# A change to a kernel

A Trainium2 kernel in raw Bass for eight cores. Each change is traced through the code before it is run; then its result is given, and at the end why.

## The inputs

From the reference program:

~~~python
D_MODEL = 1024
BATCH = 8
SEQ = 8192
DEPTH = 2
DEC_BATCH = 8
DEC_SEQ = 4096
PAST_LEN = 128
ATT_GROUPS = ((128, 1), (512, 4), (2048, 16))
ATT_HEADS = 8
ATT_HEAD_DIM = 64
ATT_GROUP_WIDTH = ATT_HEADS * ATT_HEAD_DIM
ATT_QKV_WIDTH = len(ATT_GROUPS) * 3 * ATT_GROUP_WIDTH
ROPE_DIM = ATT_HEAD_DIM // 4
ROPE_THETA = 500000.0
MLSTM_HEADS = 4
MLSTM_QK_DIM = D_MODEL // (2 * MLSTM_HEADS)
MLSTM_V_DIM = D_MODEL // MLSTM_HEADS
MLSTM_CHUNK = 128
MLSTM_IN_WIDTH = 2 * MLSTM_HEADS * MLSTM_QK_DIM + 2 * MLSTM_HEADS * MLSTM_V_DIM + 4 * MLSTM_HEADS
FFN_HIDDEN = int(math.ceil(8 * D_MODEL / 3 / 256)) * 256
N_MIXERS = 2
RMS_EPS = 1e-6
kernel_name = "hybrid_dilated_attn_mlstm_encoder"
def setup_inputs(seed: int = 0) -> dict:
    key = jax.random.key(seed)
    ks = iter(jax.random.split(key, 40))
    nrm = lambda shape, s=1.0: s * jax.random.normal(next(ks), shape, jnp.float32)
    dense = lambda fi, fo, s=1.0: nrm((fi, fo), s * fi ** -0.5)
    gain = lambda n: 1.0 + nrm((n,), 0.02)
    H = MLSTM_HEADS
    b_gates = jnp.concatenate([nrm((H,), 0.1), 3.0 + nrm((H,), 0.5), nrm((H,), 0.1), 3.0 + nrm((H,), 0.5)])
    return {
        "x_prompt": nrm((BATCH, SEQ, D_MODEL)),
        "x_sample": nrm((DEC_BATCH, DEC_SEQ, D_MODEL)),
        "c_prompt": nrm((BATCH, D_MODEL)),
        "c_sample": nrm((DEC_BATCH, D_MODEL)),
        "l0_ada_w": dense(D_MODEL, 6 * D_MODEL, 0.5),
        "l0_ada_b": nrm((6 * D_MODEL,), 0.02),
        "l0_norm1": gain(D_MODEL),
        "l0_attn_w_qkv": dense(D_MODEL, ATT_QKV_WIDTH),
        "l0_attn_w_o": dense(ATT_GROUP_WIDTH, D_MODEL),
        "l0_norm2": gain(D_MODEL),
        "l0_ffn_w_gu": dense(D_MODEL, 2 * FFN_HIDDEN),
        "l0_ffn_w_down": dense(FFN_HIDDEN, D_MODEL),
        "l1_ada_w": dense(D_MODEL, 6 * D_MODEL, 0.5),
        "l1_ada_b": nrm((6 * D_MODEL,), 0.02),
        "l1_norm1": gain(D_MODEL),
        "l1_mlstm_w_in": dense(D_MODEL, MLSTM_IN_WIDTH),
        "l1_mlstm_b_gates": b_gates,
        "l1_mlstm_head_norm": gain(MLSTM_HEADS * MLSTM_V_DIM),
        "l1_mlstm_w_out": dense(MLSTM_HEADS * MLSTM_V_DIM, D_MODEL),
        "l1_norm2": gain(D_MODEL),
        "l1_ffn_w_gu": dense(D_MODEL, 2 * FFN_HIDDEN),
        "l1_ffn_w_down": dense(FFN_HIDDEN, D_MODEL),
        "final_norm": gain(D_MODEL),
    }
~~~

## The kernel

This version passes the check below. Parts that the changes do not touch are left out, as marked.

~~~python
import numpy as np
from contextlib import ExitStack
import concourse.bass as bass
import concourse.mybir as mybir
from concourse.bass_utils import run_bass_kernel_spmd
F32 = mybir.dt.float32
BF16 = mybir.dt.bfloat16
AF = mybir.ActivationFunctionType
ALU = mybir.AluOpType
D = 1024
NK = 8
TT = 512
# ... lines 13 to 27 left out
class V:
    __slots__ = ("ap", "dep")
    def __init__(self, ap, dep):
        self.ap = ap
        self.dep = dep
# ... lines 33 to 41 left out
def _deps_of(xs):
    out = []
    for x in xs:
        if x is None or isinstance(x, (int, float)):
# ... lines 46 to 68 left out
class Prog:
    CE = ("pe", "act", "dve", "pool")
    ALLE = ("pe", "act", "dve", "pool", "sp")
    def __init__(self, nc):
# ... lines 73 to 75 left out
        self.cnt = {e: 0 for e in self.CE}
# ... lines 77 to 79 left out
        for q, n in (("sp", 28), ("pool", 20), ("act", 2)):
# ... lines 81 to 115 left out
    def blocker(self, rec):
        for d in rec.deps:
            mine = None
            for r, w in d.pend:
                if r is rec:
# ... lines 121 to 124 left out
            if mine is not None:
                return mine
        return None
    def emit(self, rec):
        if rec.done:
            return
        while True:
            b = self.blocker(rec)
            if b is None:
# ... lines 134 to 136 left out
        for d in rec.deps:
            d.pend = [x for x in d.pend if x[0] is not rec]
# ... lines 139 to 153 left out
    def run(self, threads):
# ... lines 155 to 157 left out
        live = [x for x in live if x[1] is not END]
        while live:
# ... lines 160 to 166 left out
            for r in q:
# ... lines 168 to 172 left out
                if self.blocker(r) is not None:
# ... lines 174 to 178 left out
                if best is None or t < bt:
                    best, bt = r, t
            if hit is not None:
# ... lines 182 to 184 left out
            for x in live:
# ... lines 186 to 199 left out
                if best is None or t < bt:
                    best, bt = x, t
            if step is None:
                if best is None:
# ... lines 204 to 207 left out
                assert best is not None, "nothing can go on"
# ... lines 209 to 213 left out
            if step[1] is END:
                live.remove(step)
    def _waits(self, eng, reads, writes, is_dma):
        need = {}
        def add(tok):
# ... lines 219 to 221 left out
        for d in reads:
            if d.w is not None:
                add(d.w)
        for d in writes:
            if d.w is not None and not (eng == "pe" and d.w[2] == "pe"):
                add(d.w)
            for k, (v_, e_) in d.r.items():
                if eng == "pe" and e_ == eng:
                    continue
                add((k, v_, e_))
# ... lines 232 to 264 left out
    def dma(self, q, out, in_, more=(), turn=False, after=(), gates=()):
        reads = [d for d in (in_.dep, *more) if not d.const]
        writes = [out.dep, *gates]
        dur = 0.55 if q == "pool" else 0.1
        after = list(after)
        self.later(q, lambda: self._dma(q, out, in_, reads, writes, dur, turn, after), reads, writes + after, dur)
# ... lines 271 to 308 left out
    def flush(self):
        nc = self.nc
        with nc.Block() as block:
            regs = {"pe": block.tensor, "act": block.scalar, "dve": block.vector,
                    "pool": block.gpsimd, "sp": block.sync}
            for e in self.ALLE:
# ... lines 315 to 318 left out
                def body(engine, ops=ops):
                    for waits, fn, sem, inc in ops:
                        for k, v_ in waits:
                            engine.wait_ge(k, v_)
                        if fn is not None:
                            fn(engine).then_inc(sem, inc)
                regs[e](body)
    def act(self, out, in_, func, bias=None, scale=None, accum_out=None):
        kw = {}
        if bias is not None:
            kw["bias"] = _ap(bias)
        if scale is not None:
            kw["scale"] = _ap(scale)
        if accum_out is not None:
            kw["accum_out"] = _ap(accum_out)
        o, i = out.ap, in_.ap
        self.op("act", lambda e: e.activation(out=o, in_=i, func=func, **kw),
                [in_, bias, scale], [out, accum_out],
                0.2 + 0.82e-3 * _n(in_) + (0.19 if accum_out is not None else 0))
    def tt(self, eng, out, in0, in1, op, also=()):
        o, a, b = out.ap, in0.ap, in1.ap
        self.op(eng, lambda e: e.tensor_tensor(out=o, in0=a, in1=b, op=op), [in0, in1] + list(also), [out],
                self.cost(eng, out, in0, in1))
# ... lines 342 to 347 left out
    def ts(self, eng, out, in0, s1, op0, s2=None, op1=None):
        o, a = out.ap, in0.ap
        s1a, s2a = _ap(s1), _ap(s2)
        if op1 is None:
# ... lines 352 to 392 left out
class Phase:
    def __init__(self, P, name):
        self.P = P
# ... lines 396 to 401 left out
    def sb(self, shape, dt):
        self.n += 1
        h = self.es.enter_context(self.nc.sbuf_tensor(f"{self.name}_s{self.n}", list(shape), dt))
        return Tile(h)
# ... lines 406 to 409 left out
    def __exit__(self, et, ev, tb):
        if et is None:
# ... lines 412 to 423 left out
    def sb(self, shape, dt):
        n = (2 if dt == F32 else 1)
        for k in shape[1:]:
            n *= k
        ap = self.h[0:shape[0], self.o:self.o + n]
        self.o += (n + 31) // 32 * 32
        assert self.o <= self.h.shape[1]
        if dt == F32:
            ap = ap.bitcast(F32)
        if len(shape) == 3:
            ap = ap.rearrange("p (a b) -> p a b", a=shape[1])
        return Tile(ap)
class Ring:
    def __init__(self, items):
        self.items = items
        self.i = 0
    def peek(self):
        return self.items[self.i % len(self.items)]
    def next(self):
        x = self.items[self.i % len(self.items)]
        self.i = (self.i + 1) % len(self.items)
        return x
def rws(r0, n, d):
    return slice(r0, r0 + d * (n - 1) + 1, d)
# ... lines 448 to 472 left out
def build(S0, S1):
    nc = bass.Bass("TRN2", target_bir_lowering=False)
    T = S0 + S1
    NT = T // TT
    NJ = T // 128
    SEG = ((0, S0), (S0, S1))
    def seg_of_row(r0):
        return 0 if r0 < S0 else 1
# ... lines 481 to 521 left out
    P = Prog(nc)
# ... lines 523 to 531 left out
    def load_w(ph, wd, ncols, nk=NK, c0=0, k0=0):
# ... lines 533 to 540 left out
    def load_row(t, l, s, which):
        for hf in range(2):
            P.dma("sp", t[:, hf * 512:(hf + 1) * 512],
                  V(MOD[l][s:s + 1, which * D + hf * 512: which * D + (hf + 1) * 512].to_broadcast([128, 512]),
                    dMOD[l][which * 2 + hf]))
    def load_vrow(t, idx):
        P.dma("sp", t[:], V(vrow_d[0:1, idx * D:(idx + 1) * D].to_broadcast([128, D]), dIN))
    class Ada:
# ... lines 549 to 554 left out
        def load(self, l, cb):
            aap, adep = self.aw.next()
            br, gr = self.br.next(), self.gr.next()
            which = cb // 4
            P.dma("sp", V(aap, adep), V(adaw_d[l][:, cb * 256:(cb + 1) * 256].rearrange("(k p) f -> p k f", p=128), dIN))
            o = 5 * D + 6 * D * l + cb * 256
            P.dma("sp", br[:], V(vrow_d[:, o:o + 256], dIN))
            if which in (1, 4):
                o = (2 * l + (which == 4)) * D + (cb % 4) * 256
                P.dma("sp", gr[:], V(vrow_d[:, o:o + 256], dIN))
            return aap, adep, br, gr
        def gen(self, l, cbs):
            nxt = self.load(l, cbs[0])
            for i, cb in enumerate(cbs):
# ... lines 569 to 577 left out
                P.tt("dve", mr[:], V(pap, pr), br[:], ALU.add)
                if cb // 4 in (1, 4):
                    P.stt(mr[:], mr[:], 1.0, gr[:], ALU.add, ALU.mult)
                P.dma("pool", V(MOD[l][:, cb * 256:(cb + 1) * 256], dMOD[l][cb // 2]), mr[:])
    class Norm:
        def __init__(self, ph, rstd, nx=3, nh=2, ntmp=2):
# ... lines 584 to 593 left out
        def stats(self, x):
# ... lines 595 to 600 left out
            else:
                P.ts("dve", ss[:, 0:1], ss[:, 0:1], 1.0 / D, ALU.mult, EPS, ALU.add)
                P.tt("pool", ss[:, 1:2], ss[:, 0:1], nhalf[:], ALU.pow)
            return tmp, ss
        def go(self, x, out, dep):
# ... lines 606 to 608 left out
            P.tt("dve", h[:], tmp[:], self.sh[:], ALU.add)
            P.dma("sp", V(out, dep), h[:], turn=True)
    class ResAdd:
        def __init__(self, ring):
            self.t_r = ring
        def go(self, x, ps, row):
            t = self.t_r.next()
            P.tt("dve", t[:], V(ps.h[:].rearrange("p b f -> p (b f)"), ps), row[:], ALU.mult)
            P.tt("dve", x[:], x[:], t[:], ALU.add)
# ... lines 618 to 624 left out
    def all_pieces():
        out = []
        for s, (soff, S) in enumerate(SEG):
            for b in range(S // BLK[s]):
# ... lines 629 to 636 left out
                ablk[s, b] = sum(x[5] for x in ps)
# ... lines 638 to 642 left out
    class A2:
        def __init__(self, ph, s_, o, pc, nb, npe=3):
# ... lines 645 to 656 left out
        def deps(self, g, r0, n, d):
            return dQ[g][r0 // 128:(r0 + d * (n - 1)) // 128 + 1]
        def issue_loads(self, pc):
# ... lines 660 to 667 left out
            P.dma("sp", qT[:, :, 0:nq * 128], V(QKV[g][rws(rq, 128 * nq, d), 0:512], dIN),
                  self.deps(g, rq, 128 * nq, d), turn=True)
            def kv(r, n, i, u, half):
                dep = self.deps(g, r, n, d)
                c = u * 128 + (64 if half == 1 else 0)
                P.dma("sp", V(kT.h[:, :, c:c + n], kT.deps[i]), V(QKV[g][rws(r, n, d), 512:1024], dIN), dep, turn=True)
                if half is None:
                    P.dma("sp", V(v.h[:, u:u + n // 128, :], v.deps[i]),
                          V(QKV[g][rws(r, n, d), 1024:1544].rearrange("(i p) c -> p i c", p=128), dIN), dep)
                else:
                    P.dma("sp", V(v.h[half * 64:half * 64 + 64, u, :], v.deps[i]), V(QKV[g][rws(r, n, d), 1024:1544], dIN), dep)
# ... lines 679 to 698 left out
        def prep(self, pieces, made, more):
            for i, pc in enumerate(pieces):
                yield lambda: self.npv >= i - self.nb + 1
                if made is not None:
# ... lines 703 to 749 left out
        def pv(self, pieces):
            for i, pc in enumerate(pieces):
# ... lines 752 to 758 left out
                for n in range(nq):
# ... lines 760 to 762 left out
                    for hv in range(2):
# ... lines 764 to 766 left out
                        for hh in range(4):
                            h = 4 * hv + hh
# ... lines 769 to 774 left out
                        P.copy("act", osb[:, hv, :], o[:, 0:260])
# ... lines 776 to 780 left out
                    self.free.add(two[0][2])
                    if n == nq - 1:
                        self.free.add(two[1][2])
# ... lines 784 to 796 left out
    with Phase(P, "a") as ph:
        P.dma("sp", cT[:], V(cT_d.rearrange("p (k s) -> p k s", s=2), dIN))
# ... lines 799 to 814 left out
        for _ in range(2):
# ... lines 816 to 829 left out
        def ld(t):
            x = nm.x_r.next()
            cs = cs_r.next()
            P.dma("sp", x[:], V(xin[t * 128:(t + 1) * 128, :], dIN))
            P.dma("sp", cs[:], V(rope_d[t * 128:(t + 1) * 128, :], dIN))
            xs[t] = (x, cs)
        cnt = {"prep": 0, "main": 0, "ada": 0}
        def prep():
            for t in range(NJ):
                yield lambda: cnt["main"] >= t - 1
# ... lines 840 to 850 left out
        def main():
            for t in range(NJ):
# ... lines 853 to 856 left out
                for g in range(3):
# ... lines 858 to 875 left out
                    for c, e, op in ((0, 8, ALU.subtract), (8, 0, ALU.add)):
# ... lines 877 to 885 left out
                cnt["main"] = t + 1
# ... lines 887 to 891 left out
        def prep_after():
            yield lambda: cnt["ada"] >= 1
            yield from prep()
        pieces = all_pieces()
        def attend():
            yield lambda: cnt["ada"] == 2 and cnt["main"] >= 4
            cnt["att"] = 1
            old = [t for _, t in awt]
            cv = Carve(pre)
            for k in range(4):
                t = cv.sb([128, D], BF16)
                P.dma("pool", t[:], V(wo_d[k * 128:(k + 1) * 128, :], dIN), after=old)
                wo_t.append(t)
            mem_gu(0, 0, cv)
            load_gu(0, 0, old)
        cnt["att"] = 0
        P.run([prep_after(), ada_all(), attend(),
               *a2.threads(pieces, lambda r: cnt["att"] and cnt["main"] > r // 128, lambda: cnt["main"] < NJ), main()])
        pieces = pieces[a2.n:]
    for v_ in dOG.values():
        v_.clear()
    def f1_phase(l, reg):
        fa = l == 0
        nkc = 4 if fa else 8
        XI = xin if fa else XB
        wdt = None
        with Phase(P, f"f1_{l}") as ph:
            wot = wo_t if fa else wout_t
            if fa:
                mems = [None, ph, ph, ph]
            else:
                cpre = Carve(pre)
                mems = [None, cpre, ph, ph]
            nm = Norm(ph, "pow", nx=2, nh=2, ntmp=1)
            for q in range(1, 4):
# ... lines 927 to 934 stand in the diff
            ab_r = Ring([ph.ps([128, TT], F32) for _ in range(4)])
# ... lines 936 to 942 stand in the diff
                tord = list(range(NT))
            else:
                hng = cpre.sb([128, D], F32)
                P.dma("sp", hng[:], V(hn_d, dIN))
                P.ts("dve", hng[:], hng[:], 0.5, ALU.mult)
                og_r = Ring([[ph.sb([128, D], F32) for _ in range(2)] for _ in range(1)])
                s4_r = Ring([ph.sb([128, 8], F32) for _ in range(2)])
                chain = Chain(ph, Ring([ph.ps([128, 4, 128], F32)]), Ring([ph.ps([128, 1, 512], F32)]),
                              Ring([ph.ps([128, 1, 512], F32)]), 1)
                chain.rings(ph, 3)
                chain.room = lambda n: cnt["y"] >= n - 1
                chain.save(False)
                sides = chain.threads([(1, 0), (1, 1)], True, HEAD)
                tord = list(range(S0 // TT - 1, -1, -1)) + list(range(NT - 1, S0 // TT - 1, -1))
            jord = [tt * 4 + jj for tt in tord for jj in (range(4) if fa else range(3, -1, -1))]
            xs = {}
            yts = {}
            hx = {}
            ctx = {}
            gate = {}
            def ld(n):
                j = jord[n]
                og = og_r.next()
                r = slice(j * 128, (j + 1) * 128)
                more, gates = (), ()
                if fa:
                    b = blk_of(j * 128)
                    if b not in gate:
                        gate[b] = Dep()
                        more, gates = dOG[b], [gate[b]]
                    else:
                        more = [gate[b]]
                for t_, src in zip(og, OG if fa else (HF, SO)):
                    P.dma("sp", t_[:], V(src[r, :], dIN), more, gates=gates)
                    if gates:
                        more, gates = [gate[b]], ()
                xs[n] = og
            def mix_a(og, ytm, n):
                P.tt("dve", og[0][:], og[0][:], og[1][:], ALU.add)
                P.tt("dve", og[0][:], og[0][:], og[2][:], ALU.add)
                rd = rd_r.next()
                a3 = og[0].h[:].rearrange("p (h c) -> p h c", c=65)
                P.recip(V(rd.h[:].unsqueeze(2), rd), V(a3[:, :, 64:65], og[0]))
                P.tt("dve", V(ytm.h[:].rearrange("p (h c) -> p h c", c=64), ytm), V(a3[:, :, 0:64], og[0]),
                     V(bcast(rd.h[:], 64), rd), ALU.mult)
            def mix_b(og, ytm, n):
                hf, so = og
                s4 = s4_r.next()
                h4 = hf.h[:].rearrange("p (h c) -> p h c", h=4)
                if n >= HEAD:
                    P.tt("dve", V(h4, hf), V(h4, hf), chain.outs.pop(n)[:, :, 0:256], ALU.add)
                P.act(so[:], so[:], AF.Tanh, scale=0.5)
                for h in range(4):
                    P.act(ytm[:, h * 256:(h + 1) * 256], hf[:, h * 256:(h + 1) * 256], AF.Square, accum_out=s4[:, h:h + 1])
                P.stt(so[:], so[:], 1.0, hng[:], ALU.add, ALU.mult)
                P.ts("dve", s4[:, 0:4], s4[:, 0:4], 1.0 / 256, ALU.mult, EPS, ALU.add)
                P.tt("pool", s4[:, 4:8], s4[:, 0:4], V(nhalf.h[:].to_broadcast([128, 4]), nhalf), ALU.pow)
                for h in range(4):
                    hs_ = slice(h * 256, (h + 1) * 256)
# ... lines 1002 to 1008 stand in the diff
                    yield lambda: cnt["y"] >= n - len(og_r.items) + 1
                    if fa:
                        yield lambda: ablk[blk_of(jord[n] * 128)] == 0
                    ld(n)
            def mixer():
                for n in range(NJ):
                    yield lambda: n in xs and (fa or n < HEAD or n in chain.outs) and cnt["r"] >= n - 1
                    og = xs.pop(n)
                    ytm = ytm_r.next()
                    yT = yT_r.next()
                    (mix_a if fa else mix_b)(og, ytm, n)
                    P.dma("sp", yT[:], ytm[:], turn=True)
                    yts[n] = yT
                    cnt["y"] = n + 1
            def front():
                for n in range(NJ):
                    j = jord[n]
                    yield lambda: n in yts and cnt["h"] >= n - 1
                    s = seg_of_row(j * 128)
                    if n == 0 or s != seg_of_row(jord[n - 1] * 128):
                        load_row(gt1, l, s, 2)
                    yT = yts.pop(n)
                    x = nm.x_r.next()
                    P.dma("sp", x[:], V(XI[j * 128:(j + 1) * 128, :], dIN))
                    for hf in range(2):
                        yield [yT] + wot, [pso_r]
                        pso = pso_r.next()
                        for c0 in range(0, nkc, 4):
                            if c0:
                                yield [yT] + wot, [pso]
                            P.mm([(pso.h[:], yT.h[:, c, :], wot[c].h[:, hf * 512:(hf + 1) * 512],
                                   c == 0, c == nkc - 1) for c in range(c0, c0 + 4)], [yT] + wot, [pso])
                        t = nm.tmp_r.next()
                        cols = slice(hf * 512, (hf + 1) * 512)
                        P.tt("dve", t[:, cols], pso[:], gt1[:, cols], ALU.mult)
                        P.tt("dve", x[:, cols], x[:, cols], t[:, cols], ALU.add)
# ... lines 1045 to 1047 left out
            def norm():
                for n in range(NJ):
                    j = jord[n]
                    tt, jj = j // 4, j % 4
                    yield lambda: cnt["r"] > n and cnt["main"] >= n // 4 - 1
# ... lines 1053 to 1057 left out
                    hT = ctx[tt]
                    nm.go(hx.pop(n), hT.h[:, :, jj * 128:(jj + 1) * 128], hT.deps[jj])
                    cnt["h"] = n + 1
            def unit(tt, jf):
                hT = ctx[tt]
                q = [b > jf for b in JQ].index(True) - 1
                c = (jf - JQ[q]) * 128
                wq_ = wgq[l][q]
                w = hT.deps + wq_
                pab = []
                easy = not fa or a2.npv >= a2.n
                sa = sa_r.next()
                for o in (0, 1):
                    yield w, [ab_r]
                    dst = ab_r.next()
                    pab.append(dst)
                    for k0 in (0, 4):
                        if k0:
                            yield w, [dst]
                        P.mm([(dst.h[:], wq_[k].h[:, o, c:c + 128], hT.h[:, k, :], k == 0, k == NK - 1)
                              for k in range(k0, k0 + 4)], w, [dst])
                    if o == 0:
                        if easy:
                            P.act(sa[:], dst[:], AF.Silu)
                        else:
                            P.act(sa[:], dst[:], AF.Tanh, scale=0.5)
                            P.stt(sa[:], sa[:], 1.0, dst[:], ALU.add, ALU.mult)
                mt = mt_r.next()
                if easy:
                    P.tt("dve", mt[:], sa[:], pab[1][:], ALU.mult)
                else:
                    P.stt(mt[:], sa[:], 0.5, pab[1][:], ALU.mult, ALU.mult)
                P.dma("pool", V(MT[jf * 128:(jf + 1) * 128, tt * TT:(tt + 1) * TT], Dep()), mt[:])
            def main():
                for i in range(0, NT):
                    if i == 0:
                        for q in range(4):
                            for e in range(2):
                                yield lambda: cnt["h"] >= 4 * e + 4
                                for jf in range(JQ[q], JQ[q + 1]):
                                    yield from unit(tord[e], jf)
                                if q == 3:
                                    cnt["main"] = e + 1
                    elif i > 1:
                        yield lambda: cnt["h"] >= 4 * i + 4
                        for jf in range(NJF):
                            yield from unit(tord[i], jf)
                        cnt["main"] = i + 1
            def down():
                yield lambda: a2.npv >= a2.n
                cv = Carve(reg)
                old = a2.all_deps()
                for k in range(NJF):
                    t = cv.sb([128, D], BF16)
                    P.dma("pool", t[:], V(wdn_d[l][k * 128:(k + 1) * 128, :], dIN), after=old)
                    wdt.append(t)
            def down_head():
                yield lambda: cnt["r"] == NJ
                cv = Carve(reg)
                for k in range(8):
                    t = cv.sb([128, D], BF16)
                    P.dma("pool", t[:], V(wdn_d[l][k * 128:(k + 1) * 128, :], dIN), after=wot)
                    wdt.append(t)
            cnt["r"] = 0
            wdt = []
            if fa:
                sides.append(down())
            else:
                sides.append(down_head())
            P.run([weights(), loader(), norm(), front(), mixer()] + sides + [main()])
        return wdt
    def f2_phase(l, last, extra=None, wdt=None, wnext=None):
        with Phase(P, f"f2_{l}") as ph:
            many = 1
            if len(wdt) < NJF:
                k0 = len(wdt)
                many = 3
                wdt = wdt + load_w(Carve(reg, k0 * D), wdn_d[l], D, nk=NJF - k0, k0=k0)
            mT_r = Ring([Parts(ph.sb([128, NJF, TT], BF16).h, 4) for _ in range(2)])
# ... lines 1137 to 1142 left out
            threads = [] if extra is None else [extra(ph, cnt)]
# ... lines 1144 to 1155 left out
            def ldm(tt):
                mT = mT_r.next()
                src = MT[:, tt * TT:(tt + 1) * TT].rearrange("(j p) t -> p j t", p=128)
                for q in range(4):
                    P.dma("sp", V(mT.h[:, JQ[q]:JQ[q + 1], :], mT.deps[q]), V(src[:, JQ[q]:JQ[q + 1], :], dIN))
                mts[tt] = mT
            ldm(0)
            def post(j, x):
# ... lines 1164 to 1166 left out
                P.ts("dve", ss[:, 0:1], ss[:, 0:1], 1.0 / D, ALU.mult, EPS, ALU.add)
                P.tt("pool", ss[:, 1:2], ss[:, 0:1], nhalf[:], ALU.pow)
                P.stt(o[:], x[:], ss[:, 1:2], gfin[:], ALU.mult, ALU.mult)
                r0 = j * 128
                dst = yp[r0:r0 + 128, :] if r0 < S0 else ys[r0 - S0:r0 - S0 + 128, :]
                P.dma("pool", V(dst, Dep()), o[:])
            def start(j):
# ... lines 1174 to 1179 left out
                P.dma("sp", x[:], V(XA[j * 128:(j + 1) * 128, :], dIN))
# ... lines 1181 to 1206 left out
            def main():
# ... lines 1208 to 1219 left out
                    for hf in range(2):
                        for q in range(4):
                            yield need(it, JQ[q], JQ[q + 1]), [it[2]]
                            part(it, hf, JQ[q], JQ[q + 1])
                    finish(it)
                    cnt["j"] = j + 1
            def other():
                yield lambda: cnt["j"] >= 8
                wnext()
            if wnext is not None:
                threads.append(other())
            if not last:
                threads.append(normer())
            P.run(threads + [main()])
    def ada1(ph, cnt):
        aw = [ph.sb([128, 8, 256], F32) for _ in range(2)]
        ada = Ada(ph, [(t.h[:], t) for t in aw], [ph.ps([128, 512], F32)])
        def g():
            yield from ada.gen(1, list(range(8)))
            cnt["ada"] = 1
            yield from ada.gen(1, list(range(8, 24)))
        return g()
    class Held:
        def __init__(self, q, k, v, kT, gd, deps):
            self.q, self.k, self.v, self.kT, self.gd = q, k, v, kT, gd
            self.qd, self.kd, self.vd, self.kTd, self.gdd = deps
        def g(self, c0, c1):
            return V(self.gd[:, c0:c1], self.gdd)
    class Chain:
        def __init__(self, ph, s_, u_, c_, hp):
            self.hp = hp
            self.chat = [ph.sb([128, 257], F32) for _ in range(4)]
            self.cbf = [ph.sb([128, 257], BF16) for _ in range(4)]
            self.at_r = Ring([ph.sb([128, 4, 128], BF16) for _ in range(2)])
            self.u_r = Ring([ph.sb([128, 4, 257], F32) for _ in range(2)])
            self.rr_r = Ring([ph.sb([128, 8], F32) for _ in range(2)])
            self.s_, self.u_, self.c_ = s_, u_, c_
            self.outs = {}
            self.sum = None
            self.room = lambda n: True
            self.begin = lambda: True
        def rings(self, ph, nb):
            self.qT_r = Ring([ph.sb([128, 4, 128], BF16) for _ in range(nb)])
            self.k_r = Ring([ph.sb([128, 512], BF16) for _ in range(nb)])
            self.v_r = Ring([ph.sb([128, 1028], BF16) for _ in range(nb)])
            self.gd_r = Ring([ph.sb([128, 16], F32) for _ in range(nb + 1)])
            self.kT_r = Ring([ph.sb([128, 4, 128], BF16) for _ in range(nb)])
        def save(self, out):
            for h in range(4):
                for buf, st in ((self.chat[h], ST), (self.cbf[h], SB)):
                    d = V(st[:, h * 257:(h + 1) * 257], Dep())
                    if out:
                        P.dma("pool", d, buf[:])
                    else:
                        P.dma("sp", buf[:], d)
        def threads(self, jobs, loads=None, skip=0, stop=None):
            self.ns = self.nu = skip
            self.held = {}
            self.ats = {}
            ch = []
            for dr, s in jobs:
                soff, S = SEG[s]
                order = list(range(S // 128)) if dr == 0 else list(range(S // 128 - 1, -1, -1))
                ch += [(dr, i == 0, soff + j * 128) for i, j in enumerate(order)]
            self.skip, self.prev = skip, None
            ch = ch[:stop]
            return [self.cell(ch), self.score(ch)] + ([self.loader(ch)] if loads else [])
        def load(self, n, c):
            dr, first, r0 = c
            qT, k, v, gd, kT = self.qT_r.next(), self.k_r.next(), self.v_r.next(), self.gd_r.next(), self.kT_r.next()
            P.dma("sp", qT[:], V(QT1[:, r0:r0 + 128].rearrange("(h p) t -> p h t", p=128), dQT[r0 // TT]))
            P.dma("sp", kT[:], V(KV1[r0:r0 + 128, 0:512], dKV[r0 // 128]), turn=True)
            P.dma("sp", k[:], V(KV1[r0:r0 + 128, 0:512], dKV[r0 // 128]))
            P.dma("sp", v[:], V(KV1[r0:r0 + 128, 512:1540], dKV[r0 // 128]))
            P.dma("sp", gd[:], V(GD[r0:r0 + 128, :], dGQ[r0 // TT]))
            self.held[n] = Held(qT.h[:], k.h[:], v.h[:], kT.h[:], gd.h[:], (qT, k, v, kT, gd))
        def loader(self, ch):
            nb = len(self.k_r.items)
            if self.skip:
                dr, first, r0 = ch[self.skip - 1]
                gd = self.gd_r.next()
                P.dma("sp", gd[:], V(GD[r0:r0 + 128, :], dGQ[r0 // TT]))
                self.prev = Held(None, None, None, None, gd.h[:], (None, None, None, None, gd))
            for n, c in enumerate(ch):
                if n < self.skip:
                    continue
# ... lines 1306 to 1322 left out
        def cell(self, ch):
            hp = self.hp
            prev = None
            for n, c in enumerate(ch):
                if n < self.skip:
                    continue
                dr, first, r0 = c
# ... lines 1330 to 1336 left out
                at = self.ats.pop(n)
                x = self.held.pop(n)
                us = self.u_r.next()
                rr = self.rr_r.next()
                for p_ in range(4 // hp):
                    rd = [at, x.vd, x.qd] + self.cbf[hp * p_:hp * p_ + hp]
                    yield [x.kd, x.vd], [self.c_]
                    pc = self.c_.next()
                    P.mm([(pc.h[:, b, 0:257], x.k[:, (hp * p_ + b) * 128:(hp * p_ + b + 1) * 128],
                           x.v[:, (hp * p_ + b) * 257:(hp * p_ + b + 1) * 257], True, True) for b in range(hp)],
                         [x.kd, x.vd], [pc])
                    for b in range(hp):
                        h = hp * p_ + b
                        ch_ = self.chat[h]
                        if prev is None:
                            P.copy("dve", ch_[:], pc[:, b, 0:257])
                        else:
                            P.stt(ch_[:], ch_[:], prev.g(8 + dr * 4 + h, 9 + dr * 4 + h), pc[:, b, 0:257], ALU.mult, ALU.add)
                    yield rd, [self.u_]
                    pu = self.u_.next()
                    items = []
                    for b in range(hp):
                        h = hp * p_ + b
                        va = x.v[:, h * 257:(h + 1) * 257]
                        items.append((pu.h[:, b, 0:257], at.h[:, h, :], va, True, False))
                        items.append((pu.h[:, b, 0:257], x.q[:, h, :], self.cbf[h].h[:], False, True))
                    P.mm(items, rd, [pu])
                    P.copy("act", us[:, hp * p_:hp * p_ + hp, :], pu[:, :, 0:257])
                    for b in range(hp):
                        h = hp * p_ + b
                        P.act(self.cbf[h][:], self.chat[h][:], AF.Copy, scale=x.g(8 + dr * 4 + h, 9 + dr * 4 + h))
                P.act(V(rr.h[:, 0:4].unsqueeze(2), rr), us[:, :, 256:257], AF.Abs)
                P.tt("dve", rr[:, 0:4], rr[:, 0:4], x.g(dr * 4, dr * 4 + 4), ALU.max)
                P.recip(rr[:, 4:8], rr[:, 0:4])
                P.tt("pool", us[:, :, 0:256], us[:, :, 0:256], V(bcast(rr.h[:, 4:8], 256), rr), ALU.mult)
                hv = HF[r0:r0 + 128, :].rearrange("p (h c) -> p h c", h=4)
                if dr == 0:
                    P.dma("pool", V(hv, dHF[r0 // 128]), us[:, :, 0:256])
                elif self.sum is not None:
                    P.dma("sp", self.sum[:], V(hv, dHF[r0 // 128]))
                    P.tt("dve", self.sum[:], self.sum[:], us[:, :, 0:256], ALU.add)
                    P.dma("pool", V(hv, dHF[r0 // 128]), self.sum[:])
                else:
                    self.outs[n] = us
                prev = x
                self.nu = n + 1
    HEAD = 8
    dKV = [Dep() for _ in range(NJ)]
    dGQ = [Dep() for _ in range(NT)]
    dQT = [Dep() for _ in range(NT)]
    dHF = [Dep() for _ in range(NJ)]
    reg = G.sb([128, NJF * D], BF16)
    with Phase(P, "b") as ph:
        wdt0 = f1_phase(0, reg)
        cpre = Carve(pre)
        wi = [cpre.sb([128, 3088], BF16) for _ in range(5)] + [ph.sb([128, 3088], BF16) for _ in range(3)]
        def load_wi():
            for k in range(NK):
                P.dma("pool", wi[k][:], V(win_d[k * 128:(k + 1) * 128, :], dIN))
        f2_phase(0, False, ada1, wdt0, load_wi)
        uneg = ph.sb([128, 384], F32)
        P.dma("pool", uneg[:], V(uneg_d, dIN))
        hT_r = Ring([ph.sb([128, 4, NK, 128], BF16) for _ in range(2)])
        q_r = Ring([ph.sb([128, 4, TT], BF16) for _ in range(2)])
        NB = 4
        kv_r = Ring([Parts(ph.sb([128, 2052], BF16).h, 3) for _ in range(NB)])
        kT_r = Ring([ph.sb([128, 4, 128], BF16) for _ in range(NB)])
        so_r = Ring([ph.sb([128, D], F32) for _ in range(2)])
        gt_r = Ring([ph.sb([128, 4, 16], F32) for _ in range(2)])
        ll_r = Ring([ph.sb([128, 4, 8], F32) for _ in range(2)])
        a_r = Ring([ph.sb([128, 4, 8], F32) for _ in range(2)])
        ea_r = Ring([ph.sb([128, 4, 8], F32) for _ in range(2)])
        pb_r = Ring([ph.sb([128, 64], F32) for _ in range(2)])
        gd_r = Ring([ph.sb([128, 4, 16], F32) for _ in range(3)])
        mmr = Ring([ph.ps([128, 512], F32) for _ in range(3)])
        s_r = Ring([ph.ps([128, 4, 128], F32)])
        u_r = Ring([ph.ps([128, 2, 512], F32)])
        c_r = Ring([ph.ps([128, 2, 512], F32)])
        for kv in kv_r.items:
            P.memset("pool", V(kv.h[:, 1024:2052].rearrange("p (h c) -> p h c", c=257)[:, :, 256:257], kv.deps[2]), 1.0)
        ctx = {}
        KS = float(128 ** -0.5)
        cnt = {"main": 0}
        ch = Chain(ph, s_r, u_r, c_r, 2)
        cb = Chain(ph, s_r, u_r, c_r, 2)
        cb.rings(ph, 2)
        cb.sum = ph.sb([128, 4, 256], F32)
        cb.begin = lambda: cnt["main"] >= S0 // TT + 1 and ch.nu >= S0 // 128
        def prep():
            for tt in range(NT):
                yield lambda: cnt["main"] >= tt - 1
                hT = hT_r.next()
                for jj in range(0, 4, 2):
                    P.dma("sp", hT[:, jj:jj + 2], V(HT[4 * tt + jj:4 * tt + jj + 2].rearrange("j p (k t) -> p j k t", k=NK), dIN))
                ctx[tt] = hT
        def main():
            for tt in range(NT):
                yield lambda: tt in ctx and ch.nu >= 4 * tt - 6
                hT = ctx.pop(tt)
                gt, ll, aa, ea, gd = gt_r.next(), ll_r.next(), a_r.next(), ea_r.next(), gd_r.next()
                yield [hT] + wi, [mmr]
                gp = mmr.next()
                gpv = gp.h[:, 0:64].rearrange("p (j c) -> p j c", j=4)
                for j in range(4):
                    P.mm([(gpv[:, j, :], hT.h[:, j, k, :], wi[k].h[:, 3072:3088], k == 0, k == NK - 1)
                          for k in range(NK)], [hT] + wi, [gp])
                P.tt("dve", gt[:], V(gpv, gp), V(bgt.h[:].unsqueeze(1).to_broadcast([128, 4, 16]), bgt), ALU.add)
                g4 = gt.h[:].rearrange("p j (d k h) -> p (j d) k h", d=2, k=2)
                l3 = ll.h[:].rearrange("p j (d h) -> p (j d) h", d=2)
                P.act(V(l3, ll), V(g4[:, :, 1, :], gt), AF.Exp, scale=-1.0)
                P.act(ll[:], ll[:], AF.Ln, bias=1.0)
                def mm8(lhs, rhs):
                    yield [hT] + wi, [mmr]
                    t = mmr.next()
                    P.mm([(t.h[:], lhs(k), rhs(k), k == 0, False) for k in range(4)], [hT] + wi, [t])
                    yield [hT] + wi, [t]
                    P.mm([(t.h[:], lhs(k), rhs(k), False, k == NK - 1) for k in range(4, 8)], [hT] + wi, [t])
                    return t
                qs = q_r.next()
                for c in range(4):
                    pf = yield from mm8(lambda k: wi[k].h[:, c * 128:(c + 1) * 128], lambda k: hT.h[:, :, k, :])
                    P.copy("act", qs[:, c, :], pf[:])
                P.dma("pool", V(QT1[:, tt * TT:(tt + 1) * TT].rearrange("(h p) t -> p h t", p=128), dQT[tt]), qs[:])
                yield [ll, uneg], [mmr]
                pb = mmr.next()
# ... lines 1462 to 1475 left out
                P.dma("pool", V(GD[tt * TT:(tt + 1) * TT, :].rearrange("(j p) c -> p j c", p=128), dGQ[tt]), gd[:])
                for j in range(4):
                    r0 = tt * TT + j * 128
                    n = tt * 4 + j
                    yield lambda: ch.nu >= n - NB + 1
                    kv = kv_r.next()
                    kT = kT_r.next()
                    pk = yield from mm8(lambda k: hT.h[:, j, k, :], lambda k: wi[k].h[:, 512:1024])
                    for dd in range(2):
                        P.stt(V(kv.h[:, dd * 512:(dd + 1) * 512].rearrange("p (h c) -> p h c", h=4), kv.deps[dd]),
                              V(pk.h[:].rearrange("p (h c) -> p h c", h=4), pk), KS,
                              V(bcast(ea.h[:, j, dd * 4:dd * 4 + 4], 128), ea), ALU.mult, ALU.mult)
                        if dd == 0:
                            P.dma("sp", kT[:], V(kv.h[:, 0:512], kv.deps[0]), turn=True)
                    for b in range(2):
                        pv = yield from mm8(lambda k: hT.h[:, j, k, :], lambda k: wi[k].h[:, 1024 + b * 512:1536 + b * 512])
                        P.copy("dve", V(kv.h[:, 1024 + b * 514:1024 + (b + 1) * 514].rearrange("p (h c) -> p h c", c=257)[:, :, 0:256], kv.deps[2]),
                               V(pv.h[:].rearrange("p (h c) -> p h c", c=256), pv))
                    P.dma("pool", V(KV1[r0:r0 + 128, :], dKV[r0 // 128]), V(kv.h[:, 512:2052], kv.deps[1]), [kv.deps[2]])
                    ch.held[n] = Held(qs.h[:, :, j * 128:(j + 1) * 128], kv.h[:, 0:512], kv.h[:, 1024:2052], kT.h[:], gd.h[:, j, :],
                                      (qs, kv.deps[0], kv.deps[2], kT, gd))
                    so = so_r.next()
                    for b in range(2):
                        po = yield from mm8(lambda k: hT.h[:, j, k, :], lambda k: wi[k].h[:, 2048 + b * 512:2560 + b * 512])
                        P.copy("act", so[:, b * 512:(b + 1) * 512], po[:])
                    P.dma("pool", V(SO[r0:r0 + 128, :], Dep()), so[:])
                cnt["main"] = tt + 1
        def guw():
            yield lambda: cnt["main"] >= NT - 8
            cv = Carve(reg)
            for k in range(8):
                t = cv.sb([128, D], BF16)
                P.dma("pool", t[:], V(wout_d[k * 128:(k + 1) * 128, :], dIN))
                wout_t.append(t)
            mem_gu(1, 0, Carve(reg, 10240))
            load_gu(1, 0)
        def tail():
            yield lambda: cb.nu >= HEAD
            cb.save(True)
        P.run([*ch.threads([(0, 0), (0, 1)]), *cb.threads([(1, 0)], True, 0, HEAD), prep(), main(), guw(), tail()])
    wdt1 = f1_phase(1, reg)
    f2_phase(1, True, None, wdt1)
    P.barrier()
    P.flush()
    return nc, P
_CACHE = {}
def make_in_maps(inp, S0, S1, cores):
    c = host_consts()
    rope = np.concatenate([rope_table(S0), rope_table(S1)], axis=0)
    def colmajor(v):
        return np.ascontiguousarray(np.asarray(v, np.float32).reshape(-1, 128).T)
    vrow = np.concatenate([np.asarray(inp[n], np.float32) for n in
                           ("l0_norm1", "l0_norm2", "l1_norm1", "l1_norm2", "final_norm", "l0_ada_b", "l1_ada_b")])
    vrow = np.ascontiguousarray(np.broadcast_to(vrow[None, :], (2, vrow.shape[0])))
    bg = np.ascontiguousarray(np.broadcast_to(np.asarray(inp["l1_mlstm_b_gates"], np.float32)[None, :], (128, 16)))
    hn = np.ascontiguousarray(np.broadcast_to(np.asarray(inp["l1_mlstm_head_norm"], np.float32)[None, :], (128, D)))
    shared = {
        "rope": rope, "vrow": vrow, "bgates": bg, "hnorm": hn,
        "ident": c["ident"], "amask": c["amask"], "m01": c["m01"], "uneg": c["uneg"],
        "adaw0": np.asarray(inp["l0_ada_w"], np.float32), "adaw1": np.asarray(inp["l1_ada_w"], np.float32),
        "wqkv": np.asarray(inp["l0_attn_w_qkv"], np.float32), "wo": np.asarray(inp["l0_attn_w_o"], np.float32),
        "wgu0": np.asarray(inp["l0_ffn_w_gu"], np.float32), "wgu1": np.asarray(inp["l1_ffn_w_gu"], np.float32),
        "wdn0": np.asarray(inp["l0_ffn_w_down"], np.float32), "wdn1": np.asarray(inp["l1_ffn_w_down"], np.float32),
        "win": np.asarray(inp["l1_mlstm_w_in"], np.float32), "wout": np.asarray(inp["l1_mlstm_w_out"], np.float32),
    }
    maps = []
    for i in cores:
        xp = np.asarray(inp["x_prompt"][i], np.float32)[:S0]
        xs = np.asarray(inp["x_sample"][i], np.float32)[:S1]
        cp = np.asarray(inp["c_prompt"][i], np.float32)
        cs = np.asarray(inp["c_sample"][i], np.float32)
        cT = np.stack([colmajor(cp), colmajor(cs)], axis=2).reshape(128, 16)
        m = dict(shared)
        m["xin"] = np.ascontiguousarray(np.concatenate([xp, xs], axis=0))
        m["cT"] = np.ascontiguousarray(cT)
        maps.append(m)
    return maps
# ... lines 1553 to 1563 left out
~~~

## The check

Each version is built for the chip and then run in the instruction-level simulator with its race detector on. The run must end, and the outputs must be finite and agree with the reference within bounds. A version can fail by a data race, a semaphore race, a deadlock, NaN or inf, wrong values, a read of memory that it has not written, or a refusal by the build. The simulator fills memory that was never written with NaN and refuses most reads of bytes that still belong to an earlier tile. The race detector takes semaphore waits and drains, with what follows from them, as order. Queue order serves between TensorE's matmuls and transposes, except in the row-tile case below; on another engine it does not order a compute instruction's write after an earlier compute instruction's read, whatever the distance. It also counts as data races, when nothing orders them, two engines on one PSUM bank and 32-partition quadrant, reads included; two matmuls from different row tiles of one tiling mode into one bank and quadrant; and two Pool instructions in which different Q7 cores both read or both write the same 16 partitions, the cores being counted from each operand's start partition. A wait on an engine's compute instruction covers its earlier compute instructions. Most reads of SBUF or PSUM bytes last written under another tensor's name are refused, padding included.

## Change 1, to the kernel above

~~~diff
--- before.py
+++ after.py
@@ -927,8 +927,8 @@
                 mem_gu(l, q, mems[q])
             gt1 = (ph if fa else cpre).sb([128, D], F32)
             hT_r = Ring([Parts(ph.sb([128, NK, TT], BF16).h, 4) for _ in range(2)])
-            sa_r = Ring([ph.sb([128, TT], F32)])
-            mt_r = Ring([ph.sb([128, TT], BF16) for _ in range(2 if fa else 3)])
+            sa_r = Ring([ph.sb([128, TT], F32) for _ in range(2 if fa else 1)])
+            mt_r = Ring([ph.sb([128, TT], BF16) for _ in range(3)])
             two = (ph, ph if fa else Carve(reg, 8 * D))
             yT_r = Ring([m.sb([128, nkc, 128], BF16) for m in two])
             ytm_r = Ring([m.sb([128, nkc * 128], BF16) for m in two])
@@ -936,7 +936,7 @@
             pso_r = Ring([ph.ps([128, 512], F32)])
             cnt = {"y": 0, "h": 0, "main": 0}
             if fa:
-                og_r = Ring([[ph.sb([128, 520], F32) for _ in range(3)] for _ in range(2)])
+                og_r = Ring([[ph.sb([128, 520], F32) for _ in range(3)] for _ in range(1)])
                 rd_r = Ring([ph.sb([128, 8], F32) for _ in range(2)])
                 a2 = A2(Carve(reg), [ph.ps([128, 2, 512], F32)], [ph.ps([128, 512], F32)], 2, 2, 2)
                 sides = a2.threads(split(pieces, 2), lambda r: cnt["h"] >= 4, lambda: True)
@@ -1002,7 +1002,7 @@
                     P.stt(ytm[:, hs_], hf[:, hs_], s4[:, 4 + h:5 + h], so[:, hs_], ALU.mult, ALU.mult)
             def weights():
                 for q in range(1, 4):
-                    yield lambda: cnt["h"] >= 2 + 2 * q
+                    yield lambda: cnt["h"] >= 3 * q
                     load_gu(l, q)
             def loader():
                 for n in range(NJ):
~~~

### Trace

1. The hunks, in order.
   - `sa_r` gets 2 SBUF slots of [128, 512] F32 when `fa`, else still 1.
   - `mt_r` gets 3 BF16 slots of [128, 512] in both layers (was 2 when `fa`).
   - `og_r` when `fa` goes from 2 sets to 1 set of three [128, 520] F32 tiles.
   - `weights()` now waits for `cnt["h"] >= 3 * q`, that is 3, 6, 9 for q = 1, 2, 3, in place of 4, 6, 8. It runs in both layers.
   - No PSUM bank changes.

2. Space, layer 0, per partition: `sa_r` adds 2048 bytes, `mt_r` adds 1024, `og_r` gives back 3 * 520 * 4 = 6240. The net is 3168 bytes less. Layer 1 keeps its sizes. No space refusal comes from this.

3. `sa_r`, two slots. `unit` takes `sa = sa_r.next()` once per unit. ACT writes it from `dst`, DVE reads it in `P.tt("dve", mt[:], sa[:], pab[1][:], ALU.mult)` or writes and reads it through `P.stt`. Each slot is its own tile with its own dep, and unit 2 reuses slot 0 only through `_waits`, which adds the earlier reads with `for k, (v_, e_) in d.r.items()`. Closed by that line.

4. `mt_r`, three slots. DVE writes `mt`, the pool-queue DMA to `MT` reads it, and unit 3 writes slot 0 again with that DMA's read token in its waits. Closed the same way.

5. `og_r` with one set: can the loader and mixer block each other? The gate is `cnt["y"] >= n - len(og_r.items) + 1`, now `cnt["y"] >= n`. Trip 0 needs y >= 0 and loads. The mixer then finds `n in xs`, pops it and sets `cnt["y"] = 1`. Trip 1 needs y >= 1. The last trip, NJ - 1, needs y >= NJ - 1, given by mixer trip NJ - 2. `ld(n)` is recorded after `mix_a` for n - 1, so its DMA writes take the DVE reads as waits. The `gate[b]` handling is independent of the slot count. There is no circular wait here.

6. `weights()`, q = 1: the load is recorded at h >= 3. The first consumer is `unit` for jf in JQ[1]..JQ[2], reached after q = 0, e = 1, which waited for `cnt["h"] >= 4 * e + 4` = 8. h = 3 is met on the way to 8. q = 2 at h >= 6 is likewise met before h = 8. The lower threshold for q = 1 only records its DMAs sooner, into the memory set out by `mem_gu(l, q, mems[q])`.

7. `weights()`, q = 3: the load now needs h >= 9. Who raises h to 9? `norm()` sets `cnt["h"] = n + 1`, so trip n = 8 must run. Its gate is `cnt["r"] > n and cnt["main"] >= n // 4 - 1`, and 8 // 4 - 1 = 1. Trips 0 to 7 need main >= 0 or less, so h reaches 8 and stops until main is 1.

8. Who sets main to 1? In `main()`, i = 0, the only assignment is `if q == 3: cnt["main"] = e + 1`, after `yield from unit(tord[e], jf)` over jf in JQ[3]..JQ[4] with e = 0. Those units read `wgq[l][3]`. So the q = 3 load cannot be recorded until every q = 3, e = 0 unit has been recorded. The old threshold of 8 was the highest value reachable beforehand.

9. Does `unit` wait for the load, making a deadlock? Its first yield is `yield w, [ab_r]`, with `w = hT.deps + wq_`: tile deps, not a condition on the load having been recorded. In `_waits`, `for d in reads: if d.w is not None` adds a wait only where a writer is already known. A tile with no recorded DMA gives none, so the matmul is emitted. The bodies of `mem_gu`, `load_gu` and the readiness estimate in `run` are left out. The printed split, with `mem_gu` taking the allocator and `load_gu(l, q)` taking none, points to tiles that exist before they are loaded.

10. Consequence: in layer 0, `mems[3]` is `ph`, a fresh allocation of phase f1_0. The matmul `wq_[k].h[:, o, c:c + 128]` for q = 3, e = 0 reads these bytes with no earlier write under that name. The bytes are either never written or last written under an earlier phase's tensor. The load comes afterwards in program order, and its DMA waits for the PE reads. This holds for any interleaving of the threads, since steps 7 and 8 are counter conditions.

11. Layer 1 has the same counts with `mems[3]` = `ph`, but layer 0 meets it first. A race is less likely to be reported: the late DMA writes after the recorded PE reads and waits for them.

12. Ranking: the certain fault is the q = 3 gate and up weights used before their load is recorded, refused at the first such matmul in f1_0. NaN or wrong results would only follow it. A stall is the alternative if an unseen line makes an unwritten tile block. The forecast is a read of unwritten or stale memory.

Verdict before the run: it reads memory that it has not written, or goes out of bounds (chance of passing: 3 in 100).

### Result

The version read memory that it had not written, or went out of bounds.

~~~text
RuntimeError: Attempt to read data for sbuf tensor f1_0_s28 (id: 109) accessed memory that's potentially conflicting with
  - a_s47 (line 404, 
~~~

## Trying a fix

Steps 7, 8 and 10 found this: `h` stops at 8 until the q = 3 units set `main`, so their load, gated at 9, comes late. `f1_0_s28` is likely one of its tiles; `a_s47` belongs to phase `a`, whose bytes it takes over. Capping the gate at 8 suffices.

~~~diff
--- before.py
+++ after.py
@@ -1003,5 +1003,5 @@
             def weights():
                 for q in range(1, 4):
-                    yield lambda: cnt["h"] >= 3 * q
+                    yield lambda: cnt["h"] >= min(3 * q, 8)
                     load_gu(l, q)
             def loader():
~~~

The gates become 3, 6 and 8. `main()` itself waits for `h` of 8 before the second column of q = 0, ahead of every q = 1 to 3 unit, so all three loads can be recorded in time, in both layers. The q = 3 value is that of the passing kernel. The ring changes stay, with less space used in layer 0. The remaining risk is a fault of the single `og_r` set that the first refusal hid, or a different pick order in `run`. Chance of passing: 89 in 100.

The patched version passed the check.

The run confirms the cap at 8 and shows no second fault behind the first; the patched version was not run on a chip. The patch cures the fault in both layers and gives up only the step from 8 to 9 at q = 3. That `f1_0_s28` is a q = 3 weight tile rests on left-out lines, but the q = 3 threshold is the only value in which the refused and the passing version differ. Units still have no condition on a recorded load; that order rests on how `run` picks, and a condition in `main()` would secure it.

## Why change 1 failed

The rule comes from the code: a counter that gates a load has to be able to reach its threshold before the work that reads the loaded tile. `_waits` adds a wait only `if d.w is not None`, so a matmul issued before its load is held by nothing. Before the change, `2 + 2 * q` gave 8 at q = 3, which `norm()` reaches with main still 0.

A chip would be harmed too: the code issues matmuls on weights not yet loaded, and the values would be wrong (not run).

The trace in hindsight. The forecast of the trace was right. Steps 7 and 8 decided it, and step 9 showed that no wait holds the matmul until its load is recorded. Recounted: 3, 6, 9 for the thresholds; 2048 + 1024 - 6240 = -3168 bytes; 8 // 4 - 1 = 1. Steps 9 and 10 leaned on `mem_gu`, `load_gu` and `run`, which are left out; the result shows that the read goes through instead of stalling, which fits tiles that exist beforehand. On step 10's choice between unwritten and older bytes, the message points to older ones, of the earlier phase. Step 11's account of layer 1 under the failing gate stays not run. The patched version keeps one `og_r` set and passes, which supports step 5.

To carry over. When a threshold on a progress counter moves, find the highest value that counter can reach before the work that needs the gated load, and check whether the consumer waits for the load to be recorded or only for writers already known.
